# A change to a kernel

A Trainium2 kernel in Tile. Each change is traced through the code before it is run; then its result is given, and at the end why.

## The inputs

From the reference program:

~~~python
D_MODEL = 1024
BATCH = 1
SEQ = 128
DEPTH = 4
DEC_BATCH = 1
DEC_SEQ = 256
PAST_LEN = 128
GRID_W = 64
N_MIXERS = 4
HEAD_DIM = 64
ROPE_THETA = 10000.0
Q_BLOCK = 128
WINDOW = 128
EPS = 1e-6
NEG_INF = -1e30
A_HEADS = D_MODEL // (2 * HEAD_DIM)
A_VDIM = 2 * HEAD_DIM
GQA_HEADS = D_MODEL // HEAD_DIM
GQA_KV_HEADS = GQA_HEADS // 4
GQA_GROUP = GQA_HEADS // GQA_KV_HEADS
D_KDIM = 128
D_HEADS = D_MODEL // D_KDIM
D_VDIM = D_MODEL // D_HEADS
D_FDIM = D_HEADS * D_KDIM
CHUNK = 64
D_FF = -(-8 * D_MODEL // (3 * 256)) * 256
N_LAYERS_A = (DEPTH + 3) // 4
N_LAYERS_B = (DEPTH + 2) // 4
N_LAYERS_C = (DEPTH + 1) // 4
N_LAYERS_D = DEPTH // 4
kernel_name = 'hybrid_diffusion_prefix_trunk_step'
~~~

The reference program's inputs, by name, type and shape:

~~~text
x_prompt: float32 [1, 128, 1024]
x_sample: float32 [1, 256, 1024]
c: float32 [1, 1024]
cache_a_k: float32 [1, 1, 128, 16, 64]
cache_a_v: float32 [1, 1, 128, 8, 128]
cache_b_k: float32 [1, 1, 128, 4, 64]
cache_b_v: float32 [1, 1, 128, 4, 64]
cache_c_k: float32 [1, 1, 128, 4, 64]
cache_c_v: float32 [1, 1, 128, 4, 64]
state_d: float32 [1, 1, 2, 8, 128, 128]
c_ctx: float32 [1024]
norm_mix: float32 [4, 1024]
norm_ffn: float32 [4, 1024]
w_ada: float32 [4, 1024, 6144]
b_ada: float32 [4, 6144]
w_ffn_gate: float32 [4, 1024, 2816]
w_ffn_up: float32 [4, 1024, 2816]
w_ffn_down: float32 [4, 2816, 1024]
w_qkv_a: float32 [1, 1024, 3072]
w_o_a: float32 [1, 1024, 1024]
qn_a: float32 [1, 64]
kn_a: float32 [1, 64]
subln_a: float32 [1, 128]
lam_q1_a: float32 [1, 64]
lam_k1_a: float32 [1, 64]
lam_q2_a: float32 [1, 64]
lam_k2_a: float32 [1, 64]
w_qkv_b: float32 [1, 1024, 1536]
w_o_b: float32 [1, 1024, 1024]
qn_b: float32 [1, 64]
kn_b: float32 [1, 64]
sink_b: float32 [1, 16]
w_qkv_c: float32 [1, 1024, 1536]
w_o_c: float32 [1, 1024, 1024]
qn_c: float32 [1, 64]
kn_c: float32 [1, 64]
w_in_d: float32 [1, 1024, 5120]
w_o_d: float32 [1, 1024, 1024]
gn_d: float32 [1, 128]
lb_logits_d: float32 [2, 4, 1024]
~~~

## The kernel

This version passes the check below. Parts that the changes do not touch are left out, as marked.

~~~python
from contextlib import ExitStack, contextmanager, nullcontext
import numpy as np
import concourse.bass as bass
import concourse.tile as tile
from concourse import mybir
from concourse._compat import with_exitstack
F32 = mybir.dt.float32
F32R = mybir.dt.float32r
BF16 = mybir.dt.bfloat16
AF = mybir.ActivationFunctionType
ALU = mybir.AluOpType
AX = mybir.AxisListType
PSUM = bass.MemoryType.PSUM
D = 1024
# ... lines 15 to 50 left out
LATE = 3
RS = (0,1,2,4)
# ... lines 53 to 55 left out
DBANKS = dict(acc=(4, 5, 1, 2, 3), tr=(7, 0, 6))
# ... lines 57 to 69 left out
    order = [(k, d) for k in range(last) for d in range(n)] + [(k, n) for k in range(last)]
    return order + [(last, d) for d in range(n + 1)] + [(k, d) for d in range(n + 1, 8) for k in range(KC)]
def hgrn_order():
    n = 8 - LATE
    seq = [(h, i) for h in range(n) for i in range(4)]
    return seq + [(h, i) for h in range(n, 8) for i in range(3)] + [(h, 3) for h in range(n, 8)]
def down_order():
    last = HALF - 1
    order = [(k, d) for d in (0, 1) for k in range(last)] + [(last, 0), (last, 1)]
    return order + [(k, d) for d in range(2, 8) for k in range(HALF)]
def slice_cols(li):
    if li == 0:
        return [0, 1536, 512, 2560]
    if li == 3:
        return [3072, 3584]
    return [0, 1024, 512]
def block_list():
    out = []
    for li in range(4):
        if li == 0:
            out += [("in", 0, k, c0, 512) for k in range(KC) for c0 in (2048, 1024)]
        if li == 3:
            out += [("in", li, k, c0, 128) for k in range(KC) for c0 in HCOL]
        for c0 in slice_cols(li):
            for k in range(KC):
                out.append(("in", li, k, c0, 512))
        if li == 3:
            for h, i in hgrn_order()[4:]:
                for k in range(KC):
                    out.append(("in", li, k, HCOL[i] + h * 128, 128))
        for k, d in wo_order(li):
            out.append(("o", li, k, d * 128, 128))
        for half in range(2):
            f0 = half * HALF
            rest = f0
            if half == 0:
                rest = f0 + 4
                for f in (f0, f0 + 2):
                    for k in range(KC):
                        for j in (f, f + 1):
                            out.append(("gate", li, k, j * 128, 128))
                            out.append(("up", li, k, j * 128, 128))
            for f in range(rest, f0 + HALF):
                for m in ("gate", "up"):
                    for k in range(KC):
                        out.append((m, li, k, f * 128, 128))
            for k, d in down_order():
                out.append(("down", li, f0 + k, d * 128, 128))
    return out
def ada_list():
    out = []
    for c in range(8):
        out += [(0, 0, c, True), (0, 1, c, c in SCALE_PE)]
    out += [(0, g, c, (g, c) in ADA_PE) for g in ADA_GROUPS[2:] for c in range(8)]
    return out + [(li, g, c, False) for li in (1, 2, 3) for g in ADA_GROUPS for c in range(8)]
@with_exitstack
def trunk(ctx: ExitStack, tc: tile.TileContext, a):
    nc = tc.nc
    V, S, G, T = nc.vector, nc.scalar, nc.gpsimd, nc.tensor
    const = ctx.enter_context(tc.tile_pool(name="const", bufs=1))
    big = ctx.enter_context(tc.tile_pool(name="big", bufs=1))
    wp = ctx.enter_context(tc.tile_pool(name="wp", bufs=W_BUFS))
    wk = ctx.enter_context(tc.tile_pool(name="wk", bufs=5))
    sm = ctx.enter_context(tc.tile_pool(name="sm", bufs=4))
    ada_ctx = ctx.enter_context(ExitStack())
    adap = ada_ctx.enter_context(tc.tile_pool(name="adap", bufs=1))
    pp = ctx.enter_context(tc.tile_pool(name="pp", bufs=1, space=PSUM))
    ring = {}
    def banks(**kinds):
        ring.clear()
        for kind, ids in kinds.items():
            ring[kind] = [ids, 0]
    def bank_at(i):
        return pp.tile([128, 512], F32, name=f"b{i}", tag=f"b{i}")
    def load(name, shape, src, eng=None, pool=const):
        t = pool.tile(shape, F32, name=name, tag=name)
        (eng or nc.sync).dma_start(out=t, in_=src)
        return t
    def work(n=TOK):
        return wk.tile([128, n], F32, name="w", tag="w")
# ... lines 150 to 155 stand in the diff
    condT = adap.tile([128, KC, 2], F32, name="condT")
    nc.sync.dma_start(out=condT, in_=a["condT"])
    condP = adap.tile([128, KC, 32], F32, name="condP")
    V.memset(condP, 0.0)
    quarter = adap.tile([128, 2], F32, name="quarter")
    condb = adap.tile([128, 2, D], F32, name="condb")
    x = big.tile([128, KC, TOK], F32, name="x")
    ident = load("ident", [128, 128], a["ident"], nc.scalar)
    bada = load("bada", [128, 4, 48], a["bada"], nc.scalar)
    norms = load("norms", [128, 4, 2, 8], a["norms"], nc.scalar)
    ones = const.tile([128, 128], F32, name="ones")
    V.memset(ones, 1.0)
    eps = const.tile([128, 1], F32, name="eps")
    V.memset(eps, EPS)
    junk = adap.tile([128, UC], BF16, name="junk")
    hold = {}
    def behind(what):
        return tc.issue_after(hold[what]) if what in hold else nullcontext()
    blocks = block_list()
    n_units = sum(b[4] for b in blocks) // UC
    st = dict(dma=0, split=0, blk=0, col=0, raw={}, hi={}, lo={}, look=3)
    def w_dma():
        u = st["dma"]
        if u >= n_units:
            return
        st["dma"] += 1
        t = wp.tile([128, UC], F32, name="raw", tag="raw", bufs=RAW_BUFS)
        nc.sync.dma_start(out=t, in_=a["w"][u])
        st["raw"][u] = t
    def w_hi():
        u = len(st["hi"])
        if u >= n_units:
            return
        while st["dma"] <= u:
            w_dma()
        hi = wp.tile([128, UC], F32R, name="wh", tag="wh")
        S.copy(out=hi, in_=st["raw"][u])
        st["hi"][u] = hi
    def w_lo():
        u = st["split"]
        if u >= n_units:
            return
        st["split"] += 1
        lo = wp.tile([128, UC], F32R, name="wl", tag="wl")
        with tc.high_priority(offset=SPLIT_PRIO), behind("w"):
            V.tensor_tensor(out=lo, in0=st["raw"].pop(u), in1=st["hi"][u].bitcast(F32), op=ALU.subtract)
        st["lo"][u] = lo
        w_dma()
    def w_split():
        if len(st["hi"]) == st["split"]:
            w_hi()
        w_lo()
    def take(*key, look=None):
        b = blocks[st["blk"]]
        assert b == key, (b, key)
        st["blk"] += 1
        u, o = divmod(st["col"], UC)
        st["col"] += b[4]
        while st["split"] <= min(u + (st["look"] if look is None else look), n_units - 1):
            w_split()
        return st["hi"][u][:, o:o + b[4]], st["lo"][u][:, o:o + b[4]]
    adas = ada_list()
    ad = dict(dma=0, done=0, raw={}, limit=192, load=184, held=0, pool=adap, cond=condb, junk=junk)
    mods, formed = {}, {}
    def mod_tile(li):
        if li not in mods:
            mods[li] = sm.tile([128, 48, 2], F32, name="mod", tag="mod", bufs=2)
        return mods[li]
    dram = ctx.enter_context(tc.tile_pool(name="dram", bufs=1, space=bass.MemoryType.DRAM))
    saved = dram.tile([2, D], F32, name="saved")
    def load_cond(t):
        nc.sync.dma_start(out=t.rearrange("p a b -> p (a b)"), in_=saved.rearrange("a b -> (a b)").partition_broadcast(128))
    def more_ada(pool):
        t = pool.tile([128, 2, D], F32, name="cond3")
        load_cond(t)
        ad.update(pool=pool, cond=t, junk=pool.tile([128, UC], BF16, name="junk3"), load=192)
        while ada_dma():
            pass
    def ada_dma():
        i = ad["dma"]
# ... lines 236 to 248 left out
    def ada_finish(li, g):
        m = mod_of(li, g)
        V.tensor_tensor(out=m, in0=m, in1=bada[:, li, g * 8:g * 8 + 8].unsqueeze(2).to_broadcast([128, 8, 2]),
                        op=ALU.add)
        if g in (1, 4):
            V.scalar_tensor_tensor(out=m, in0=m, scalar=1.0,
                                   in1=norms[:, li, g // 4, :].unsqueeze(2).to_broadcast([128, 8, 2]),
                                   op0=ALU.add, op1=ALU.mult)
    def ada_parts():
# ... lines 258 to 263 left out
        raw = ad["raw"].pop(i)
# ... lines 265 to 268 left out
        def reduce(j):
            V.tensor_tensor_reduce(out=ad["junk"], in0=raw, in1=ad["cond"][:, j, :], op0=ALU.mult, op1=ALU.add,
# ... lines 271 to 273 left out
        def product():
            t = tbank()
            for k in range(KC):
                r = k % 4 * 32
                T.matmul(out=t[r:r + 32, 0:128], lhsT=condP[:, k, :], rhs=raw[:, k * 128:k * 128 + 128],
# ... lines 279 to 283 left out
        def turn(row):
            t = tbank()
            T.matmul(out=t[:, 0:2], lhsT=row, rhs=quarter, start=True, stop=True)
            V.tensor_copy(out=out, in_=t[:, 0:2])
        def finish():
            formed[li, g] = formed.get((li, g), 0) + 1
# ... lines 290 to 301 left out
    def ada_until(li, g):
        end = max(i for i, e in enumerate(adas) if e[:2] == (li, g)) + 1
# ... lines 304 to 307 left out
    def rsqrt_parts(out, ss, scale, alloc):
# ... lines 309 to 312 left out
        def newton():
            V.tensor_scalar(out=v2, in0=ss, scalar1=-0.5 * scale, scalar2=-0.5 * EPS, op0=ALU.mult, op1=ALU.add)
            V.tensor_tensor(out=v2, in0=v2, in1=ln, op=ALU.mult)
            V.tensor_tensor(out=v2, in0=v2, in1=ln, op=ALU.mult)
            V.scalar_tensor_tensor(out=out, in0=v2, scalar=1.5, in1=ln, op0=ALU.add, op1=ALU.mult)
        return root, newton
    def rsqrt(out, ss, scale, shape, alloc):
        for part in rsqrt_parts(out, ss, scale, alloc):
            part()
    def mm3(out, lh, ll, rh, rl, start, stop):
        T.matmul(out=out, lhsT=lh, rhs=rh, start=start, stop=False)
        T.matmul(out=out, lhsT=lh, rhs=rl, start=False, stop=False)
        T.matmul(out=out, lhsT=ll, rhs=rh, start=False, stop=stop)
    nrm = {}
    def track(d):
# ... lines 328 to 333 left out
        V.tensor_tensor(out=nrm["acc"], in0=nrm["acc"], in1=sq, op=ALU.add)
    def x_update(d, ps, gate):
        for c0, c1, j in ((0, NP, 0), (NP, TOK, 1)):
            V.scalar_tensor_tensor(out=x[:, d, c0:c1], in0=ps[:, c0:c1], scalar=gate[:, d, j:j + 1],
                                   in1=x[:, d, c0:c1], op0=ALU.mult, op1=ALU.add)
    def pair(c, rows, lows):
# ... lines 340 to 342 left out
        raw = [ad["raw"].pop(2 * c + g) for g in range(2)]
# ... lines 344 to 351 left out
        def product():
            t = bank[0] = tbank()
            for g in range(n):
                for k in range(KC):
                    p = k % 4 * 32
                    T.matmul(out=t[p:p + 32, g * 128:g * 128 + 128], lhsT=condP[:, k, :],
                             rhs=raw[g][:, k * 128:k * 128 + 128], start=k < 4, stop=k >= 4)
            S.copy(out=row[:, 0:n, :], in_=t[:, 0:n * 128].rearrange("p (g n) -> p g n", g=n))
            if n == 1:
                for j in range(2):
                    V.tensor_tensor_reduce(out=junk, in0=raw[1], in1=condb[:, j, :], op0=ALU.mult, op1=ALU.add,
# ... lines 363 to 366 left out
        def turn():
            t = bank[0][:, 256:260]
            for g in range(n):
                T.matmul(out=t[:, 2 * g:2 * g + 2], lhsT=row[:, g, :], rhs=quarter, start=True, stop=True)
            V.tensor_copy(out=m[:, c:8 * n:8, :], in_=t[:, 0:2 * n].rearrange("p (g j) -> p g j", g=n))
            V.tensor_tensor(out=m[:, c:16:8, :], in0=m[:, c:16:8, :],
                            in1=bada[:, 0, c:16:8].unsqueeze(2).to_broadcast([128, 2, 2]), op=ALU.add)
            V.scalar_tensor_tensor(out=m[:, 8 + c, :], in0=m[:, 8 + c, :], scalar=1.0,
                                   in1=norms[:, 0, 0, c:c + 1].to_broadcast([128, 2]), op0=ALU.add, op1=ALU.mult)
        return product, turn
    def first_products(att, aside):
# ... lines 378 to 392 left out
        for _ in range(WARM):
            T.matmul(out=idle[:, 0:128], lhsT=ones, rhs=ones, start=True, stop=True)
        V.reduce_sum(out=quarter, in_=ident.rearrange("p (j i) -> p i j", i=32)[:, 0:2, :], axis=AX.X)
        ss = tbank()[:, :TOK]
        for c in range(KC):
            S.activation(out=sq[:, c, :], in_=x[:, c, :], func=AF.Square)
            if c % 2:
                V.tensor_tensor(out=sq[:, c, :], in0=sq[:, c - 1, :], in1=sq[:, c, :], op=ALU.add)
                T.matmul(out=ss, lhsT=ones, rhs=sq[:, c, :], start=c == 1, stop=c == KC - 1)
# ... lines 402 to 421 left out
        def products(k, i):
            wh, wl = take("in", 0, k, (2048, 1024)[i], 512, look=0 if k < KC - 1 else None)
            for p, (xs, ws) in enumerate(((hh, wh), (hh, wl), (hl, wh))):
                for t in range(3):
                    T.matmul(out=ps[3 * i + t], lhsT=xs[:, k, t * 128:t * 128 + 128], rhs=ws,
# ... lines 427 to 459 left out
    def modulated(c, r, sc, sh, hh, hl):
# ... lines 461 to 466 left out
        for c0, c1, j in ((0, NP, 0), (NP, TOK, 1)):
            ins = V.scalar_tensor_tensor(out=hl[:, c, c0:c1], in0=xr[:, c0:c1], scalar=sh[:, c, j:j + 1],
                                         in1=hh[:, c, c0:c1].bitcast(F32), op0=ALU.add, op1=ALU.subtract)
        if c == HOLD:
            hold["ada"] = ins.ins
    class Norm:
# ... lines 473 to 491 left out
        def rms(self):
            ss = tbank()[:, :TOK]
            T.matmul(out=ss, lhsT=ones, rhs=nrm["acc"], start=True, stop=True)
# ... lines 495 to 509 left out
    def proj_slices(li, hh, hl, cols, post, ids, step, pend=(), pops=1):
        pend = list(pend)
        for i, c0 in cols:
            ps = [bank_at(j) for j in ids[i]]
            for k in range(KC):
# ... lines 515 to 519 left out
                for t in range(3):
                    c = slice(t * 128, t * 128 + 128)
                    T.matmul(out=ps[t], lhsT=hh[:, k, c], rhs=wh, start=k == 0, stop=False)
                    T.matmul(out=ps[t], lhsT=hh[:, k, c], rhs=wl, start=False, stop=False)
                for t in range(3):
                    c = slice(t * 128, t * 128 + 128)
                    T.matmul(out=ps[t], lhsT=hl[:, k, c], rhs=wh, start=False, stop=k == KC - 1)
# ... lines 527 to 531 left out
    def early(li, nd, ps, weights, hh, hl, step=0):
        todo = list(range(KC))
        for k in range(KC):
            for f, (wh, wl) in enumerate(weights(k)):
# ... lines 536 to 543 left out
    def w_o(li, oh, ol, late):
# ... lines 545 to 548 left out
        kinds = ("s", "s", "s", "s", "o", "o", "s", "s") if li < 3 else ("acc",) * n + ("tr",) + ("acc",) * (7 - n)
# ... lines 550 to 570 left out
    def ffn(li, nd, pool):
        hh, hl = (pool.tile([128, KC, NX], F32R, name=n, tag=n) for n in ("fhh", "fhl"))
        gate = mod_of(li, 5)
        for half in range(2):
# ... lines 575 to 592 left out
            def evac_early(j, gp, up):
# ... lines 594 to 596 left out
                for c0, c1, j2 in ((0, NP, 0), (NP, TOK, 1)):
                    V.scalar_tensor_tensor(out=g[:, c0:c1], in0=u[:, c0:c1], scalar=bu[:, j2:j2 + 1],
                                           in1=g[:, c0:c1], op0=ALU.add, op1=ALU.mult)
# ... lines 600 to 613 left out
            for j in range(rest, HALF):
                ps = [bank() for _ in range(2)]
                for m, name in enumerate(("gate", "up")):
# ... lines 617 to 643 left out
    def attn_layer(li, att, nd):
# ... lines 645 to 663 left out
        def keys():
            return (big.tile([128, nkc, 512], F32, name="kT", tag="fh"),
                    big.tile([128, 4, vw], F32, name="vt", tag="fl"))
# ... lines 667 to 679 left out
        def load_caches():
            nc.sync.dma_start(out=kT[:, :, 0:128], in_=a["ck" + n])
            nc.sync.dma_start(out=vt[:, 0, :], in_=a["cv" + n])
        def prepare():
# ... lines 684 to 688 left out
            if diff:
                for i in range(2):
                    V.tensor_tensor_reduce(out=junk[:, 0:64], in0=lamv[:, 2 * i, :], in1=lamv[:, 2 * i + 1, :],
                                           op0=ALU.mult, op1=ALU.add, scale=1.0, scalar=0.0,
# ... lines 693 to 695 left out
                V.tensor_scalar(out=lam[:, 3:4], in0=lam[:, 2:3], scalar1=0.8 - 0.6, scalar2=-1.0,
                                op0=ALU.add, op1=ALU.mult)
                V.tensor_scalar(out=subg, in0=subg, scalar1=0.8, scalar2=None, op0=ALU.mult)
            if li == 1:
                V.tensor_copy(out=mk[:, 2, :], in_=ident)
                both = work()
                rest, part = both[:, 0:16], both[:, 16:32]
                V.tensor_copy(out=rest, in_=sink)
                for j in range(3):
                    V.tensor_copy(out=sink3, in_=rest)
                    if j == 0:
                        V.tensor_scalar(out=part, in0=sink3, scalar1=ident[:, 0:1], scalar2=None, op0=ALU.mult)
                    else:
                        V.scalar_tensor_tensor(out=part, in0=sink3, scalar=ident[:, j:j + 1], in1=part,
                                               op0=ALU.mult, op1=ALU.add)
                    V.tensor_tensor(out=rest, in0=rest, in1=sink3, op=ALU.subtract)
                V.tensor_copy(out=sink3, in_=part)
# ... lines 713 to 715 left out
        def post_norm(ps, which, col, nh, tchunk, copied=False):
# ... lines 717 to 747 left out
            def rot(t):
                def go():
# ... lines 750 to 767 left out
                    V.tensor_tensor(out=xh, in0=t1[:, :w], in1=t2[:, :w], op=ALU.add)
                return go
            def turn(t):
                def go():
                    tb = tbank()
                    nt = nh // 2
                    for j in range(nt):
                        T.transpose(tb[:, j * 128:j * 128 + 128], xs[t][:, j * 128:j * 128 + 128], ident)
# ... lines 776 to 792 left out
        def put_v(ps, c0, o, w):
            def go():
                for t in range(3):
                    S.copy(out=vt[:, VPOS[t], o:o + w], in_=ps[t][:, c0:c0 + w])
                nc.gpsimd.dma_start(out=a["v" + n][:, o:o + w], in_=vt[:, 3, o:o + w])
# ... lines 798 to 806 left out
        events, state, out, last = {}, {}, {}, [None]
        def at(e, rank, f, *args):
            events.setdefault(e, []).append((rank, len(events.get(e, [])), f, args))
        TORD = (1, 2, 0)
        def stats_of(c):
            if ("st", c) not in state:
                state["st", c] = sm.tile([128, 8, 6], F32, name="ast", tag="ast", bufs=3)
            return state["st", c]
        def scores(i, c, t):
# ... lines 816 to 819 left out
            for m, ps in enumerate(maps):
                lo = 64 * m
                T.matmul(out=ps[:, :nk], lhsT=qT[lo:lo + 64, c, t * 128:t * 128 + 128],
                         rhs=kT[lo:lo + 64, kc, k0:k0 + nk], start=True, stop=not masked)
            if masked:
                o = 256 if t == 1 else 128
                for ps in maps:
                    T.matmul(out=ps[:, o:o + 128], lhsT=mk[:, 2, :], rhs=mk[:, t - 1, :], start=False, stop=True)
            if li == 1:
                for m, ps in enumerate(maps):
                    hn = c // 4 * 8 + m * 4 + c % 4
                    T.matmul(out=ps[:, nk:nk + 1], lhsT=onesb, rhs=sink3[:, hn:hn + 1], start=True, stop=True)
            state["s", i] = [ps[:, :nk + (li == 1)] for ps in maps]
        def maxima(m, i, c, t):
            j, ps = 2 * t + m, state["s", i][m]
            V.tensor_reduce(out=stats_of(c)[:, 0, j:j + 1], in_=ps, op=ALU.max, axis=AX.X, negate=True)
        def exps(i, c, t):
            st_ = stats_of(c)
            state["p", i] = []
            for m, ps in enumerate(state.pop(("s", i))):
# ... lines 840 to 843 left out
                state["p", i].append(p[:, :w - (li == 1)])
        def inverse(i, c, t):
            j = slice(2 * t + int(diff), 2 * t + 2)
# ... lines 847 to 851 left out
        def combine(i, c, t):
            p = state["p", i]
            V.scalar_tensor_tensor(out=p[0], in0=p[1], scalar=stats_of(c)[:, 2, 2 * t:2 * t + 1], in1=p[0],
                                   op0=ALU.mult, op1=ALU.add)
        def divide(m, i, c, t):
            p, j = state["p", i][m], 2 * t + m
            last[0] = V.tensor_scalar(out=p, in0=p, scalar1=stats_of(c)[:, 2, j:j + 1], scalar2=None, op0=ALU.mult)
        def turn_p(i, c, t):
            p = state.pop(("p", i))
            w = 128 if t == 0 else TOK
            if diff:
                tb = tbank()
                for j in range(w // 128):
                    T.transpose(tb[:, j * 128:j * 128 + 128], p[0][:, j * 128:j * 128 + 128], ident)
                pt = att.tile([128, TOK], F32, name="pt", tag="pt", bufs=3)
                S.copy(out=pt[:, :w], in_=tb[:, :w])
                state["pt", i] = pt
                return
            if t == 0:
                tb = tbank()
                for m in range(2):
                    T.transpose(tb[:, m * 128:m * 128 + 128], p[m], ident)
                pt = att.tile([128, 256], F32, name="ptp", tag="ptp", bufs=2)
                S.copy(out=pt, in_=tb[:, :256])
                state["pt", i] = [pt[:, m * 128:m * 128 + 128] for m in range(2)]
                return
            if t == 1:
                state["pts", c] = [att.tile([128, 3, 256], F32, name="pts", tag="pts", bufs=2) for _ in range(2)]
            state["pt", i] = state["pts", c]
            for m in range(2):
                tb = tbank()
                for j in range(3):
                    T.transpose(tb[:, j * 128:j * 128 + 128], p[m][:, j * 128:j * 128 + 128], ident)
                S.copy(out=state["pts", c][m][:, :, (t - 1) * 128:t * 128],
                       in_=tb[:, :TOK].rearrange("p (k q) -> p k q", q=128))
        def pv(i, c, t):
            pt = state.pop(("pt", i))
            if ("o", c) not in state:
                state["o", c] = bank("o")
            o = state["o", c]
            if diff:
                kcs = (3,) if t == 0 else (0, 1, 2)
                for j, kc in enumerate(kcs):
                    T.matmul(out=o[:, t * 128:t * 128 + 128], lhsT=pt[:, j * 128:j * 128 + 128],
                             rhs=vt[:, kc, c * 128:c * 128 + 128], start=j == 0, stop=j == len(kcs) - 1)
# ... lines 897 to 899 left out
            for kc in (3,) if t == 0 else range(3):
                for m in range(2):
                    g = c // 4 * 2 + m
                    rows, vc = slice(m * 64, m * 64 + 64), slice(g * 64, g * 64 + 64)
                    if t == 0:
                        T.matmul(out=o[rows, 0:128], lhsT=vt[:, 3, vc], rhs=pt[m], start=True, stop=True)
                    else:
                        T.matmul(out=o[rows, 128:384], lhsT=vt[:, kc, vc], rhs=pt[m][:, kc, :],
                                 start=kc == 0, stop=kc == 2)
        def finish(c):
            o = state.pop(("o", c))[:, :TOK]
            st_ = state.pop(("st", c))
            if not diff:
                S.copy(out=out["oh"][:, c, :], in_=o)
                state["f", c] = o
# ... lines 915 to 919 left out
            state["f", c] = o, st_, osb
        def finish_low(c):
            V.tensor_tensor(out=out["ol"][:, c, :], in0=state.pop(("f", c)), in1=out["oh"][:, c, :].bitcast(F32),
                            op=ALU.subtract)
        def finish_2(step, c):
            o, st_, osb = state["f", c]
# ... lines 926 to 929 left out
            elif step == 1:
                V.scalar_tensor_tensor(out=v, in0=ssq, scalar=1.0 / 128, in1=v, op0=ALU.mult, op1=ALU.add)
# ... lines 932 to 937 left out
            elif step == 4:
                V.scalar_tensor_tensor(out=y, in0=u, scalar=1.5, in1=y, op0=ALU.add, op1=ALU.mult)
            else:
# ... lines 941 to 943 left out
                state["osb", c] = osb
        def turn_o(c):
            oh, ol = out["oh"], out["ol"]
            osb = state.pop(("osb", c))
            tb = tbank()[:, :TOK]
            for t in range(3):
                T.transpose(tb[:, t * 128:t * 128 + 128], osb[:, t * 128:t * 128 + 128], ident)
# ... lines 951 to 968 left out
        for i, (c, t) in enumerate(items):
            args = (i, c, t)
            at(i, 0, scores, *args)
            if diff:
                at(i + 1, RK[0], inverse, *args)
                at(i, RK[1], maxima, 0, *args)
                at(i + 1, RK[2], coefficient, *args)
                at(i, RK[3], maxima, 1, *args)
                at(i + 1, RK[4], combine, *args)
                at(i, 3, exps, *args)
                for rank, what in ADA_A[i % len(ADA_A)]:
                    at(i, rank, fill, what)
                at(i + int(RK[6] < 0), abs(RK[6]), fill_end)
            else:
                at(i + 1, 1, maxima, 0, *args)
                at(i + 1, 1.1, maxima, 1, *args)
                at(i + 1, 3, exps, *args)
                at(i + cl, 3.1, inverse, *args)
                for m in range(2):
                    at(i + cl, 3.2, divide, m, *args)
            at(i + tl, r0 + 4, turn_p, *args)
            at(i + pl, r0 + 5, pv, *args)
            if i % 3 == 2:
                at(i + pl, r0 + 6, finish, c)
                if not diff:
                    at(i + pl + 1, 3.3, finish_low, c)
                if diff:
                    f = i + pl
                    for step_, (e, r) in enumerate(FIN):
                        at(f + e, r, finish_2, step_, c)
                    at(f + FIN[-1][0] + 1, r0 + 4.5, turn_o, c)
# ... lines 1000 to 1006 left out
        if diff:
            banks(tr=(6, 7))
            with tc.manual_schedule(engines={mybir.EngineType.PE, mybir.EngineType.DVE}):
                hh, hl, ps = first_products(att, load_small)
            kT, vt = keys()
            qT = att.tile([128, KC, TOK], F32, name="qT", tag="qT")
            def step(i, k):
                ada_step(ADA_QKV[i][k])
                if i == 3 and k == 0:
                    banks(s=(0, 1, 2, 4), o=(3, 5), tr=(6,))
# ... lines 1017 to 1024 left out
            pend = proj_slices(li, hh, hl, list(enumerate(slice_cols(li))), post, ids, step, pend)
        else:
            kT, vt = keys()
# ... lines 1028 to 1032 left out
            banks(tr=(6, 7))
# ... lines 1034 to 1042 left out
            def turn_in():
                tm.extend(bank_at(i) for i in (3, 4, 5))
                for t in range(3):
                    for b in range(4):
                        T.transpose(tm[t][:, b * 128:b * 128 + 128], fm[b][:, t * 128:t * 128 + 128], ident)
            def step(i, k):
                if todo:
                    nd.make(todo.pop(0), hh, hl)
                if i == 2 and k == 0:
                    banks(s=(0, 1, 2, 4), o=(3, 5), tr=(6,))
# ... lines 1053 to 1062 left out
            pend = proj_slices(li, hh, hl, list(enumerate(rest, 1)), post, ids, step, pend, POPS)
        for key, tag in (("oh", "hh"), ("ol", "hl")):
            out[key] = big.tile([128, KC, TOK], F32R, name=key, tag=tag)
        if "s" not in ring:
            banks(s=(0, 1, 3, 4), o=(2, 5), tr=(6, 7))
        else:
            ring["tr"][0] = (7, 6)
# ... lines 1070 to 1072 left out
        with tc.manual_schedule(engines={mybir.EngineType.PE, mybir.EngineType.DVE}) if man else nullcontext():
# ... lines 1074 to 1086 left out
    def hgrn_layer(li, dp, nd):
        st["look"] = LOOKM[3]
        vt = dp.tile([128, 3, D], F32, name="vd", tag="vd")
# ... lines 1090 to 1103 left out
        V.tensor_tensor(out=mx, in0=lbt[:, :, 0, :], in1=lbt[:, :, 1, :], op=ALU.max)
# ... lines 1105 to 1109 left out
        V.tensor_tensor(out=mx, in0=lbt[:, :, 0, :], in1=lbt[:, :, 1, :], op=ALU.add)
        for i in (2, 3):
            V.tensor_tensor(out=mx, in0=mx, in1=lbt[:, :, i, :], op=ALU.add)
        V.reciprocal(out=mx, in_=mx)
        for i in range(4):
            V.tensor_tensor(out=lbt[:, :, i, :], in0=lbt[:, :, i, :], in1=mx, op=ALU.mult)
        V.tensor_tensor(out=lb, in0=lbt[:, :, 0, :], in1=lbt[:, :, 1, :], op=ALU.add)
        for i in (2, 3):
            V.tensor_tensor(out=lb, in0=lb, in1=lbt[:, :, i, :], op=ALU.add)
        V.tensor_tensor(out=lb, in0=lb, in1=lbt[:, :, 0, :], op=ALU.subtract)
        V.tensor_scalar(out=oml, in0=lb, scalar1=-1.0, scalar2=1.0, op0=ALU.mult, op1=ALU.add)
        def post(i, ps):
            def go(t):
                return lambda: S.copy(out=vt[:, t, i * 512:i * 512 + 512], in_=ps[t])
            return [go(t) for t in range(3)]
        banks(tr=(6,))
# ... lines 1126 to 1128 left out
        hs = {0: {i: nd.shifted(p) for i, p in enumerate(ps)}}
# ... lines 1130 to 1134 left out
        for f in proj_slices(li, hh, hl, list(enumerate(slice_cols(li))), post, ids, step):
# ... lines 1136 to 1150 left out
        def gate_sig(h):
            gt = hs[h]["gt"] = tmp("gt", max(2, LATE))
            S.activation(out=gt, in_=hs[h][3], func=AF.Sigmoid)
        def gate_mul(h):
            gt = hs[h]["gt"]
            V.scalar_tensor_tensor(out=gt, in0=hs[h][3], scalar=gn[:, 0:1], in1=gt, op0=ALU.mult, op1=ALU.mult)
        def last_gates():
            S.preload_act_table_set(SIGM)
            for h in range(8 - LATE, 8):
                gate_sig(h)
                gate_mul(h)
            S.preload_act_table_set(LN_EXP)
        def gates(h):
            q = hs[h]
            qp = q[0]
            qs = tmp("qs", 1)
            S.preload_act_table_set(SIGM)
            S.activation(out=qs, in_=qp, func=AF.Sigmoid)
            f = []
            for d in range(2):
                f.append(tmp(f"f{d}", 1))
                S.activation(out=f[d], in_=q[1 + d], func=AF.Sigmoid)
            if h < 8 - LATE:
                gate_sig(h)
            S.preload_act_table_set(LN_EXP)
            ks = []
            for d in range(2):
                V.tensor_scalar(out=f[d], in0=f[d], scalar1=oml[:, d, h:h + 1], scalar2=lb[:, d, h:h + 1],
                                op0=ALU.mult, op1=ALU.add)
                k = tmp(f"k{d}", 1)
                V.tensor_scalar(out=k, in0=f[d], scalar1=-1.0, scalar2=1.0, op0=ALU.mult, op1=ALU.add)
                ks.append(k)
                S.activation(out=f[d], in_=f[d], func=AF.Ln)
            V.tensor_tensor(out=qs, in0=qp, in1=qs, op=ALU.mult)
            if h < 8 - LATE:
                gate_mul(h)
            for d in range(2):
                cum, ec = tmp("cum", 1), tmp(f"qd{d}", 2)
                if d == 0:
                    V.tensor_tensor_scan(out=cum, data0=rst[:, 0, :], data1=f[d], initial=0.0,
                                         op0=ALU.mult, op1=ALU.add)
                else:
                    V.tensor_tensor_scan(out=cum[:, ::-1], data0=rst[:, 1, ::-1], data1=f[d][:, ::-1], initial=0.0,
                                         op0=ALU.mult, op1=ALU.add)
                e = 63 if d == 0 else 0
                c3 = cum.rearrange("p (c j) -> p c j", j=64)
                S.activation(out=ec, in_=cum, func=AF.Exp)
                V.tensor_tensor(out=f[d].rearrange("p (c j) -> p c j", j=64),
                                in0=c3[:, :, e:e + 1].to_broadcast([128, 6, 64]), in1=c3, op=ALU.subtract)
                S.activation(out=f[d], in_=f[d], func=AF.Exp)
                S.activation(out=cum, in_=cum, func=AF.Exp, scale=-1.0)
                dec = sm.tile([128, 6], F32, name="dec", tag="dec", bufs=4)
                V.tensor_copy(out=dec, in_=ec.rearrange("p (c j) -> p c j", j=64)[:, :, e])
                V.tensor_tensor(out=ec, in0=ec, in1=qs, op=ALU.mult)
                ko, ki = f[d], ks[d]
                V.tensor_tensor(out=ko, in0=f[d], in1=ks[d], op=ALU.mult)
                V.tensor_tensor(out=ki, in0=cum, in1=ks[d], op=ALU.mult)
                q["qd", d], q["ki", d], q["ko", d], q["dec", d] = ec, ki, ko, dec
            s0 = dp.tile([128, 2, 128], F32, name="s0", tag="s0", bufs=2)
            nc.gpsimd.dma_start(out=s0, in_=a["state"][h])
            q["s0"] = s0
        def rec_a(h):
            q = hs[h]
            at_ = tbank()
            for d in range(2):
                for t in range(3):
                    for c in range(2):
                        o = t * 128 + c * 64
                        T.matmul(out=at_[c * 64:c * 64 + 64, d * 192 + t * 64:d * 192 + t * 64 + 64],
                                 lhsT=q["ki", d][:, o:o + 64], rhs=q["qd", d][:, o:o + 64], start=True, stop=True)
            for d in range(2):
                for c in range(2):
                    r = slice(c * 64, c * 64 + 64)
                    V.tensor_tensor(out=attm[d][r, :, c * 64:c * 64 + 64],
                                    in0=at_[r, d * 192:d * 192 + 192].rearrange("p (t j) -> p t j", j=64),
                                    in1=tri[r, d, :].unsqueeze(1).to_broadcast([64, 3, 64]), op=ALU.mult)
                    if d:
                        V.tensor_tensor(out=attm[0][r, :, c * 64:c * 64 + 64], in0=attm[0][r, :, c * 64:c * 64 + 64],
                                        in1=attm[1][r, :, c * 64:c * 64 + 64], op=ALU.add)
            for d in range(2):
                tb = tbank()[:, :TOK]
                for t in range(3):
                    T.transpose(tb[:, t * 128:t * 128 + 128], q["ko", d][:, t * 128:t * 128 + 128], ident)
                kt = tmp(f"kt{d}", 1)
# ... lines 1235 to 1266 stand in the diff
            for t in range(3):
                T.matmul(out=o[:, t * 128:t * 128 + 128], lhsT=attm[0][:, t, :], rhs=vt[:, t, h * 128:h * 128 + 128],
                         start=t == 0, stop=False)
            todo = [[], []]
            for j in range(5):
                for d in range(2):
                    if j == 3:
                        c, s = ORD[d][4], q["sv"][:, d, 3, :]
                    elif j == 4:
                        c, s = (5 if d == 0 else 2), q["sv"][:, d, 2, :]
                    else:
                        c, s = ORD[d][j], q["s0"][:, d, :] if j == 0 else q["sv"][:, d, j - 1, :]
                    todo[c % 2].append((c, s, d))
            todo = [todo[i % 2][i // 2] for i in range(10)]
            for i, (c, s, d) in enumerate(todo):
                r = c % 2 * 64
                T.matmul(out=o[r:r + 64, c // 2 * 128:c // 2 * 128 + 128], lhsT=q["qd", d][:, c * 64:c * 64 + 64],
                         rhs=s, start=False, stop=i >= 8)
        def rec_d(h):
            q = hs[h]
            o = q["o"]
            ss, r = tiny(), tiny()
            sq = work()
            for t in range(3):
                S.activation(out=sq[:, t * 128:t * 128 + 128], in_=o[:, t * 128:t * 128 + 128], func=AF.Square,
                             accum_out=ss[:, t:t + 1])
            rsqrt(r[:, 0:3], ss[:, 0:3], 1.0 / 128, None, lambda: tiny()[:, 0:3])
            on = q["on"] = tmp("on", max(1, LATE))
            V.tensor_tensor(out=on.rearrange("p (t e) -> p t e", e=128),
                            in0=o[:, :TOK].rearrange("p (t e) -> p t e", e=128),
                            in1=r[:, 0:3].unsqueeze(2).to_broadcast([128, 3, 128]), op=ALU.mult)
        def rec_f(h):
            q = hs.pop(h)
            tb = tbank()[:, :TOK]
            for t in range(3):
                T.transpose(tb[:, t * 128:t * 128 + 128], q["on"][:, t * 128:t * 128 + 128], ident)
            r = q["on"]
            V.tensor_tensor(out=r, in0=tb, in1=q["gt"], op=ALU.mult)
            S.copy(out=oh[:, h, :], in_=r)
            V.tensor_tensor(out=ol[:, h, :], in0=r, in1=oh[:, h, :].bitcast(F32), op=ALU.subtract)
        seq = hgrn_order()
        slot = {x: n for n, x in enumerate(seq)}
        plan = {}
        def at(i, f):
            plan.setdefault(i, []).append(f)
        ready = [slot[h, 3 if h < 8 - LATE else 2] for h in range(8)]
        for h in range(8):
            n = ready[h + 1] if h < 7 else ready[7] + N7
            at(n, lambda h=h: rec_a(h))
            at(n + RS[0], lambda h=h: rec_b(h, 0))
# ... lines 1317 to 1323 stand in the diff
        for n, (h, i) in enumerate(seq):
            if h:
                proj(h, i)
            for f in plan.pop(n, []):
                f()
        late = []
        for i in sorted(plan):
            late += plan[i]
        return w_o(li, oh, ol, late)
    def body():
        nd = None
        for li in range(4):
            ad["limit"] = (LIM0, 144, 184, 184)[li]
            if li == 3:
                while ad["done"] < ad["load"]:
                    ada_step()
                ada_ctx.close()
            with ExitStack() as es:
                pool = es.enter_context(tc.tile_pool(name=f"mix{li}", bufs=1))
                nd = attn_layer(li, Att(pool), nd) if li < 3 else hgrn_layer(li, pool, nd)
            banks(acc=(2, 3, 4, 5, 0, 1) if li < 3 else (5, 1, 0, 2, 3, 4), tr=(6, 7))
            ad["limit"] = min((li + 2) * 48 - LIMF, ad["load"]) if li < 3 else 192
            st["look"] = LOOKF[li]
            with ExitStack() as es:
                if li == 3:
                    more_ada(es.enter_context(tc.tile_pool(name="ada3", bufs=1)))
                nd = ffn(li, nd, es.enter_context(tc.tile_pool(name=f"ffn{li}", bufs=1)))
    class Att:
        BUFS = dict(xh=3, p=7)
        def __init__(self, pool):
            self.pool = pool
        def tile(self, shape, dt, name, tag, bufs=None):
            return self.pool.tile(shape, dt, name=name, tag=tag, bufs=bufs or self.BUFS.get(tag, 1))
    cosin = const.tile([128, 2, 2, 64], F32, name="cosin")
    a0s = [big.tile([128, 4, D], F32, name="a0s", tag=tag) for tag in ("fh", "fl")]
    with tc.manual_schedule(engines={mybir.EngineType.Activation, mybir.EngineType.SP}):
        body()
def rope_constants():
    tok = np.arange(256)
    row, col = (tok // 64).astype(np.float32), (tok % 64).astype(np.float32)
    inv = (10000.0 ** (-np.arange(0, 32, 2, dtype=np.float32) / 32)).astype(np.float32)
    ang = np.stack([row[:, None] * inv, col[:, None] * inv], axis=1)
    cos, sin = np.cos(ang).astype(np.float32), np.sin(ang).astype(np.float32)
    c = np.stack([cos, cos], axis=2).reshape(256, 64)
    s = np.stack([-sin, sin], axis=2).reshape(256, 64)
    both = np.stack([c, s]).reshape(2, 2, 128, 64)
    return np.ascontiguousarray(both.transpose(2, 0, 1, 3)).reshape(128, 256)
def lay_out(inp):
    f = np.float32
    i = {k: np.asarray(v) for k, v in inp.items()}
    out = {}
    xc = np.concatenate([i["x_prompt"][0], i["x_sample"][0]], axis=0)
    out["x"] = xc.T.reshape(8, 128, 384).transpose(1, 0, 2)
    out["cond"] = np.stack([i["c_ctx"], i["c"][0]])
    out["bada"] = i["b_ada"].reshape(4, 48, 128).transpose(2, 0, 1)
    out["norms"] = np.stack([i["norm_mix"], i["norm_ffn"]], axis=1).reshape(4, 2, 8, 128).transpose(3, 0, 1, 2)
    out["ident"] = np.eye(128, dtype=f)
    heads = [h for j in range(8) for h in ((j // 4) * 8 + j % 4, (j // 4) * 8 + 4 + j % 4)]
    perm = np.concatenate([np.arange(h * 64, h * 64 + 64) for h in heads])
    win = [i["w_qkv_a"][0]]
    for m in ("b", "c"):
        w = i[f"w_qkv_{m}"][0]
        win.append(np.concatenate([w[:, :1024][:, perm], w[:, 1024:]], axis=1))
    win.append(i["w_in_d"][0])
    wo = [i[f"w_o_{m}"][0] for m in "abcd"]
    wo[1:3] = [w[perm] for w in wo[1:3]]
    mats = {"in": win, "o": wo, "gate": i["w_ffn_gate"], "up": i["w_ffn_up"], "down": i["w_ffn_down"]}
    blocks = block_list()
    total = sum(b[4] for b in blocks)
    pack = np.empty((total // UC, 128, UC), f)
    pos = 0
    for m, li, k, c0, w in blocks:
        u, o = divmod(pos, UC)
        pack[u, :, o:o + w] = mats[m][li][k * 128:(k + 1) * 128, c0:c0 + w]
        pos += w
    out["w"] = pack
    entries = ada_list()
    ada = np.empty((len(entries), 128, 1024), f)
    for n, (li, g, c, pe) in enumerate(entries):
        w = i["w_ada"][li][:, g * 1024 + c * 128:g * 1024 + c * 128 + 128]
        ada[n] = w.reshape(8, 128, 128).transpose(1, 0, 2).reshape(128, 1024) if pe else w.T
# ... lines 1405 to 1433 left out
    out["state"] = i["state_d"][0, 0].transpose(1, 2, 0, 3)
    return {k: np.ascontiguousarray(v) for k, v in out.items()}
OUTS = {
    "y": (128, 8, 384), "ka": (128, 1024), "va": (128, 1024), "kb": (128, 256), "vb": (128, 256),
    "kc": (128, 256), "vc": (128, 256), "new_d": (8, 128, 2, 128),
}
def kernel(**inputs):
    import concourse.bacc as _bacc
    import concourse.tile as _tile
    from concourse import mybir as _mybir
    from concourse.bass_utils import run_bass_kernel_spmd as _run
# ... lines 1445 to 1447 left out
    for name, v in data.items():
        arrays[f"in_{name}_dram"] = v
        aps[name] = nc.dram_tensor(f"in_{name}_dram", v.shape, _mybir.dt.from_np(v.dtype), kind="ExternalInput").ap()
    for name, shape in OUTS.items():
        aps[name] = nc.dram_tensor(f"out_{name}_dram", shape, F32, kind="ExternalOutput").ap()
# ... lines 1453 to 1456 left out
    y = np.ascontiguousarray(got["y"].transpose(1, 0, 2).reshape(1024, 384).T)
    return (
# ... lines 1459 to 1462 left out
        np.ascontiguousarray(got["new_d"].transpose(2, 0, 1, 3))[None, None],
    )
~~~

## The check

Each version is built for the chip and then run in the instruction-level simulator with its race detector on. The run must end, and the outputs must be finite and agree with the reference within bounds. A version can fail by a data race, a semaphore race, a deadlock, NaN or inf, wrong values, a read of memory that it has not written, or a refusal by the build. The simulator fills memory that was never written with NaN and refuses most reads of bytes that still belong to an earlier tile. Tile gives a tile its slot at its first write; tiles of one tag take their slots in the order in which the code first writes them, while other ready work may be reordered; a deadlock over slots is found when the kernel is built.

## Change 1, to the kernel above

~~~diff
--- before.py
+++ after.py
@@ -150,6 +150,9 @@
     def bank(kind="acc"):
         r = ring[kind]
         r[1] += 1
+        import sys as _s
+        if kind == "tr" and 0 in r[0] and 7 in r[0]:
+            fr=_s._getframe(2); print("TR", r[0][(r[1]-1)%len(r[0])], fr.f_code.co_name, fr.f_locals.get("h"), fr.f_locals.get("part"))
         return bank_at(r[0][(r[1] - 1) % len(r[0])])
     def tbank():
         return bank("tr")
@@ -1235,32 +1238,37 @@
                 S.copy(out=kt, in_=tb)
                 q["kt", d] = kt
         ORD = ((2, 3, 4, 0, 1), (5, 4, 3, 1, 0))
-        def rec_b(h, d):
+        COUPLES = ((((0, 2), (0, 3)), ((0, 4), (0, 1))),
+                   (((0, 0), (1, 5)), ((1, 4), (1, 3)), ((1, 0), (1, 1))))
+        def rec_b(h, part):
             q = hs[h]
-            if d == 0:
+            if part == 0:
                 q["sv"] = dp.tile([128, 2, 5, 128], F32, name="sv", tag="sv", bufs=1)
-            sv = q["sv"]
+                q["kv"] = {}
+            sv, kv = q["sv"], q["kv"]
             bk = [tbank() for _ in range(2)]
-            at_ = {}
-            for c in ORD[d]:
-                used = sum(1 for cc in at_ if cc % 2 == c % 2)
-                out = at_[c] = bk[c % 2][:, used * 128:used * 128 + 128]
-                r = slice((c % 2) * 64, (c % 2) * 64 + 64)
-                t = c // 2
-                T.matmul(out=out, lhsT=q["kt", d][r, t * 128:t * 128 + 128], rhs=vt[r, t, h * 128:h * 128 + 128],
-                         start=True, stop=True)
-            prev = q["s0"][:, d, :]
-            for j in range(3):
+            with tc.manual_schedule(engines={mybir.EngineType.PE}):
+                for n, couple in enumerate(COUPLES[part]):
+                    for side, (d, c) in enumerate(couple):
+                        out = kv[d, c] = bk[side][:, n * 128:n * 128 + 128]
+                        r, t = slice(side * 64, side * 64 + 64), c // 2
+                        T.matmul(out=out, lhsT=q["kt", d][r, t * 128:t * 128 + 128],
+                                 rhs=vt[r, t, h * 128:h * 128 + 128], start=True, stop=True)
+            def state(d, j):
                 c = ORD[d][j]
+                if j == 3:
+                    V.tensor_copy(out=sv[:, d, 3, :], in_=kv[d, c])
+                    return
+                prev = q["s0"][:, d, :] if j == 0 else sv[:, d, j - 1, :]
                 V.scalar_tensor_tensor(out=sv[:, d, j, :], in0=prev, scalar=q["dec", d][:, c:c + 1],
-                                       in1=at_[c], op0=ALU.mult, op1=ALU.add)
-                prev = sv[:, d, j, :]
-            V.tensor_copy(out=sv[:, d, 3, :], in_=at_[ORD[d][3]])
-            c = ORD[d][4]
-            V.scalar_tensor_tensor(out=sv[:, d, 4, :], in0=sv[:, d, 3, :], scalar=q["dec", d][:, c:c + 1],
-                                   in1=at_[c], op0=ALU.mult, op1=ALU.add)
-            if d:
-                nc.gpsimd.dma_start(out=a["new_d"][h], in_=sv[:, :, 4, :])
+                                       in1=kv[d, c], op0=ALU.mult, op1=ALU.add)
+            if part == 0:
+                for j in range(3):
+                    state(0, j)
+                return
+            for d, j in ((0, 3), (0, 4), (1, 0), (1, 1), (1, 2), (1, 3), (1, 4)):
+                state(d, j)
+            nc.gpsimd.dma_start(out=a["new_d"][h], in_=sv[:, :, 4, :])
         def rec_c(h):
             q = hs[h]
             o = q["o"] = tbank()
@@ -1317,7 +1325,7 @@
             at(n + RS[1], lambda h=h: rec_b(h, 1))
             at(n + RS[2], lambda h=h: rec_c(h))
             at(n + RS[2], lambda h=h: rec_d(h))
-            at(n + RS[3] if h < 8 - LATE else max(n + RS[3], len(seq)), lambda h=h: rec_f(h))
+            at(n + RS[3] - (h == 7 - LATE) if h < 8 - LATE else max(n + RS[3], len(seq)), lambda h=h: rec_f(h))
         for h in range(8):
             at(ready[h], lambda h=h: gates(h))
         at(slot[7, 3], last_gates)
~~~

### Trace

1. Hunks in order.
   - `bank`: adds a `print` with `_s._getframe(2)` when the `tr` ring contains 0 and 7. No device instruction.
   - `rec_b(h, d)` becomes `rec_b(h, part)`: new table `COUPLES`, dict `q["kv"]`, two `tbank()` tiles per part, matmuls under `manual_schedule` for PE, state updates in a helper `state(d, j)`, DMA of `sv[:, :, 4, :]` at the end of part 1. PSUM tags `b7`, `b0`, `b6` and SBUF tag `sv` are touched.
   - The schedule: `rec_f(h)` for `h == 7 - LATE` (h = 4) moves one slot earlier.

2. Debug print. Does the frame walk break tracing? `bank` is reached through `tbank` or directly from a layer function, so two outer frames exist, and `.get` tolerates missing names. It only prints at build time.

3. Are chunk and side consistent in `COUPLES`? Part 0 has (0,2) on side 0, (0,3) on side 1, (0,4) on 0, (0,1) on 1. Part 1 has (0,0)/(1,5), (1,4)/(1,3), (1,0)/(1,1). Every c has c % 2 equal to its side, so `r, t = slice(side * 64, side * 64 + 64), c // 2` picks the same rows as the old code. All ten (d, c) of `ORD` appear once. The columns reach 3 × 128 = 384 of 512 in one bank.

4. Do two row tiles write one bank? Side 0 uses rows 0-63 and only `bk[0]`; side 1 uses rows 64-127 and only `bk[1]`. The Trainium skill's PSUM page says different row tiles must not access one bank at the same time; the separation by side keeps them apart. Each product is a single matmul with `start=True`, so clearing bits in the bank harms no open sum.

5. Are the state values right? Part 0 runs state(0,0..2) with c = 2, 3, 4, all produced in part 0. Part 1 runs (0,3) with c = 0 as a copy, (0,4) with c = 1, then d = 1 with c = 5, 4, 3, 1, 0. The prev of (d,4) is `sv[:, d, 3, :]`, matching the old code. For (1,0) it is `q["s0"][:, 1, :]`. The arithmetic equals the old, and each vector instruction has at most one PSUM tensor input.

6. One product crosses calls: `kv[0,1]` is written in part 0's `bk[1]` and read in part 1 by state(0,4). Can its bank be handed out in between? `DBANKS` gives `tr=(7, 0, 6)`, three banks in rotation, one slot per tag (`bufs=1`). The line that installs it in the layer is left out; the print's test for 7 and 0 names that ring. With part 0 at ring positions p and p+1 and part 1 directly after it, part 1 gets p+2 and p+3 ≡ p. Its second bank is part 0's `bk[0]`, whose products were all read in part 0. Position p+1, with `kv[0,1]`, is spared. This holds only if no other `tbank()` comes between.

7. Run the slots. With LATE = 3, `seq` has 20 entries for h 0-4, then 9 for h 5-7 at positions 20-28, then (5,3), (6,3), (7,3) at 29-31. `ready` is 3, 7, 11, 15, 19, 22, 25, 28. So n(h) = 7, 11, 15, 19, 22, 25, 28 for h = 0..6, and 28 + N7 for h = 7. With `RS = (0,1,2,4)`:
   - h = 0: a and part 0 at 7, part 1 at 8, c and d at 9, f at 11.
   - h = 1: at slot 11, f(0) is appended first, then a(1), part 0; part 1 at 12 has nothing in front. `gates(2)` at 11 takes no bank. Same for h = 2 and h = 3: f(1) at 15, f(2) at 19.
   - h = 4: a and part 0 at 22, part 1 at 23. But f(3) is at 19 + 4 = 23, and the loop over h appends it before part 1 of h = 4.
   - h = 5: n = 25. f(4) formerly at 26 would sit in front of part 1 of h = 5; the third hunk moves it to 25, ahead of a(5). That case is closed.
   So h = 4 remains: `rec_f(3)` runs `tb = tbank()` between the two parts.

8. Banks at h = 4. Part 0 takes p, p+1; f(3) takes p+2; part 1 takes p+3 ≡ p for `bk[0]` and p+4 ≡ p+1 for `bk[1]`. The new `bk[1]` has the tag of the tile that still holds `kv[0,1]`, whose reader state(0,4) comes later in the code. Its first write, matmul (1,5), must wait for that read.

9. Does that wait close into a cycle, or does the vector engine simply read first? Under `manual_schedule` PE keeps (0,0), (1,5), (1,4), (1,3), (1,0), (1,1).
   - (0,0) goes into the new `bk[0]`; the old tile there is fully read, so it issues.
   - (1,5) waits for the old p+1 tile, i.e. for state(0,4).
   - state(0,4) reads `sv[:, 0, 3, :]`, written by state(0,3).
   - state(0,3) reads `kv[0, 0]` in the new `bk[0]`. Matmuls (1,4) and (1,0) write that same bank and are traced before it. Tile orders any two engines on one bank of a tensor, different columns included, so state(0,3) waits for (1,0).
   - (1,0) stands behind (1,5) on PE.
   The ring is (1,5) → state(0,4) → state(0,3) → (1,0) → (1,5). No engine outside it can break it. If the ordering were by bytes only, state(0,3) could run after (0,0) and the ring would open; bank-level tracking makes it close.

10. Does the old version share this? There each call read all its own products before returning, so no product outlived another `tbank()`. Carrying `kv[0,1]` over is new.

11. Remaining places. `sv` keeps `bufs=1`, and its readers in `rec_c(h)` precede the next head's part 0. f(4) at 25 needs `q["on"]` from d(4) at 24, present. For h = 7, N7 is left out, so its neighbours cannot be placed. The DMA follows both states in the same tile.

12. Weighing: the arithmetic, shapes and row tiles are sound. The certain fault is the extra ring advance by f(3) at slot 23, which makes part 1 of h = 4 ask for the bank its own vector chain still has to read. A cycle over slots is found when the kernel is built, so a deadlock is forecast.

Verdict before the run: it deadlocks (chance of passing: 9 in 100).

### Result

The version deadlocked.

~~~text
DeadlockException: Deadlock detected!
Tile s0_15423 (needed by I-15424, InstDMACopy from kernel.py::1213) is waiting for a slot of tag 's0' (without tag= or offset=, a tile's tag is its name) of pool 'mix3' (bufs=2); all of that tag's slots are held by s0_14951, s0_15180.
Tile b7_15221 (needed by I-15225, InstMatmult from kernel.py::1255) is waiting for a slot of tag 'b7' (without tag= or offset=, a tile's tag is its name) of pool 'pp' (bufs=1); all of that tag's slots are held by b7_15128.
Tile b0_15357 (needed by I-15358, InstMatmult from kernel.py::1236) is waiting for a slot of tag 'b0' (without tag= or offset=, a tile's tag is its name) of pool 'pp' (bufs=1); all of that tag's slots are held by b0_15270.
Tile raw_15430 (needed by I-15431, InstDMACopy from kernel.py::186) is waiting for a slot of tag 'raw' (without tag= or offset=, a tile's tag is its name) of pool 'wp' (bufs=4); all of that tag's slots are held by raw_15069, raw_15187, raw_15244, raw_15305.
Tile b3_15536 (needed by I-15543, InstMatmult from kernel.py::326) is waiting for a slot of tag 'b3' (without tag= or offset=, a tile's tag is its name) of pool 'pp' (bufs=1); all of that tag's slots are held by b3_15182.
If the tiles on a line above must be live at the same time, raise bufs= for their tag or give some of them another tag.
  line 1461, in kernel: with _tile.TileContext(nc) as tc:
~~~

## Trying a fix

Steps 8 and 9 found it. `b7_15221`, needed by I-15225 at line 1255, is head 4's new `bk[1]`; its holder `b7_15128` carries `kv[0,1]`. The `b0`, `b3`, `s0` and `raw` lines are likely followers. Part 0 must save that product itself, whatever tiles come between.

~~~diff
--- before.py
+++ after.py
@@ -1266,4 +1266,6 @@
                 for j in range(3):
                     state(0, j)
+                V.tensor_copy(out=sv[:, 0, 4, :], in_=kv[0, 1])
+                kv[0, 1] = sv[:, 0, 4, :]
                 return
             for d, j in ((0, 3), (0, 4), (1, 0), (1, 1), (1, 2), (1, 3), (1, 4)):
~~~

Part 0 then reads all four of its products, so both banks are released by code before any later `tbank()`, at every head and for any N7. The saved value sits in the unused column block 4 of `sv`; `state(0, 4)` overwrites it elementwise in place, with unchanged arithmetic and no new space. One vector copy per head is added. The remaining risk is a second fault hidden by the deadlock, around `manual_schedule` or left-out lines. Chance of passing: 88 in 100.

The patched version passed the check.

The pass bears out the cause: with (0, 1) copied out in part 0, nothing has to keep its bank across a foreign `tbank()`. The patch cures the fault for the check (it was not run on a chip) and keeps the whole change. It adds one vector copy in each of eight heads, and the debug print stays. The `at` line that places `rec_f(3)` is another place to mend for head 4; whether head 7 would be safe with it rests on N7, which is left out.

## Why change 1 failed

The deciding rule is Tile's: with one slot per tag, a new tile's first write waits for the last use of the old tile, and two engines on one bank of a tensor are serialized, even over different columns. A reader of the old bank that itself waits for matmuls behind that first write in PE's fixed order can then never run. Before the change each `rec_b` call read all its own products before it returned, so every bank it used could be released by code already traced.

On a chip. The build stops while the instructions are being ordered, so no program exists and nothing reaches a chip.

The trace in hindsight. The forecast was right.

Step 7 decided it, by finding `rec_f(3)` at 23 between the two parts; steps 8 and 9 turned that into the cycle. Recounted, among heads 0 to 6 only head 4 has a `rec_f` between its parts.

Step 6 left open which ring the layer installs, since that line is left out; the waiting b7 and b0 fit `tr=(7, 0, 6)` begun at 7. Step 9's doubt about bytes against banks is settled for the bank reading by Tile's rule; the message names no such pair, and the patched version's pass does not test it. Step 11's order of `sv` between heads 6 and 7 rests on N7, which is left out; the patched version passed with that order untouched.

To carry over. When a split routine keeps a PSUM product alive from one part to the next on a rotating ring of one-slot banks, list every allocation from that ring that the schedule places between the parts, head by head. Where one falls there and the old product's bank is handed out again, check that the reader of the old product waits for nothing that stands behind the first write to that bank's next tile.
